# A change to a kernel

A Trainium2 kernel in Tile. Each change is traced through the code before it is run; then its result is given, and at the end why.

## The inputs

From the reference program:

~~~python
D_MODEL = 1024
BATCH = 1
SEQ = 512
DEPTH = 2
GRID_W = 64
CTX_LEN = 256
N_EVEN = (DEPTH + 1) // 2
N_ODD = DEPTH // 2
HEAD_DIM = 64
ATT_HEADS = D_MODEL // (2 * HEAD_DIM)
KV_HEADS = ATT_HEADS // 4
Q_DIM = ATT_HEADS * HEAD_DIM
KV_DIM = KV_HEADS * HEAD_DIM
ATT_COLS = Q_DIM + 2 * KV_DIM
WINDOW = 128
BLOCK = 128
SPAN = BLOCK + 2 * WINDOW
AXIS_DIM = HEAD_DIM // 2
ROPE_BASE = 10000.0
RWKV_N = 64
RWKV_HEADS = D_MODEL // (2 * RWKV_N)
RWKV_DIM = RWKV_HEADS * RWKV_N
DECAY_LORA = 64
ICLR_LORA = 64
GATE_LORA = 128
RWKV_COLS = 3 * RWKV_DIM + DECAY_LORA + ICLR_LORA + GATE_LORA
RWKV_SPLITS = [RWKV_DIM, 2 * RWKV_DIM, 3 * RWKV_DIM,
               3 * RWKV_DIM + DECAY_LORA, 3 * RWKV_DIM + DECAY_LORA + ICLR_LORA]
IN_COLS = ATT_COLS + RWKV_COLS
FOURIER_GROUPS = 4
D_FF = 4 * D_MODEL
N_MOD = 6
NORM_EPS = 1e-6
GN_EPS = 64e-5
NEG_INF = -1e30
kernel_name = "hybrid_swa_rwkv7_fnet_dit"
_drawn_inputs = setup_inputs
def setup_inputs(seed: int = 0) -> dict:
    key = jax.random.key(seed)
    ks = iter(jax.random.split(key, 40))
    nrm = lambda shape, s: jax.random.normal(next(ks), shape, jnp.float32) * s
    uni = lambda shape: jax.random.uniform(next(ks), shape, jnp.float32, 0.0, 0.6)
    D = D_MODEL
    return {
        "x": nrm((BATCH, SEQ, D), 1.0),
        "c": nrm((BATCH, D), 1.0),
        "ctx": nrm((BATCH, CTX_LEN, D), 1.0),
        "c_ctx": nrm((D,), 1.0),
        "ada_w": nrm((DEPTH, D, N_MOD * D), 0.5 * D ** -0.5),
        "ada_b": nrm((DEPTH, N_MOD * D), 0.01),
        "norm1_g": 1.0 + nrm((DEPTH, D), 0.02),
        "norm2_g": 1.0 + nrm((DEPTH, D), 0.02),
        "mix_w_in": nrm((N_EVEN, D, IN_COLS), D ** -0.5),
        "mix_w_out": nrm((N_EVEN, Q_DIM + RWKV_DIM, D), (Q_DIM + RWKV_DIM) ** -0.5),
        "attn_sink": nrm((N_EVEN, ATT_HEADS), 0.5),
        "shift_mu_prev": uni((N_EVEN, RWKV_COLS)),
        "shift_mu_next": uni((N_EVEN, RWKV_COLS)),
        "decay_w0": nrm((N_EVEN, 2, RWKV_DIM), 0.5),
        "decay_w2": nrm((N_EVEN, 2, DECAY_LORA, RWKV_DIM), 0.1),
        "iclr_a0": nrm((N_EVEN, 2, RWKV_DIM), 0.5),
        "iclr_a2": nrm((N_EVEN, 2, ICLR_LORA, RWKV_DIM), 0.1),
        "gate_g2": nrm((N_EVEN, GATE_LORA, RWKV_DIM), GATE_LORA ** -0.5),
        "key_kk": 0.85 + nrm((N_EVEN, RWKV_DIM), 0.05),
        "key_ka": 1.0 + nrm((N_EVEN, RWKV_DIM), 0.05),
        "bonus_rk": nrm((N_EVEN, RWKV_HEADS, RWKV_N), 0.1),
        "lnx_g": 1.0 + nrm((N_EVEN, RWKV_DIM), 0.02),
        "lnx_b": nrm((N_EVEN, RWKV_DIM), 0.01),
        "fourier_w_out": nrm((N_ODD, D, D), D ** -0.5),
        "mlp_w1": nrm((DEPTH, D, D_FF), D ** -0.5),
        "mlp_w2": nrm((DEPTH, D_FF, D), D_FF ** -0.5),
        "final_g": 1.0 + nrm((D,), 0.02),
    }
def setup_inputs(seed=0):
    import zlib
    import numpy as np
    out = dict(_drawn_inputs(seed))
    spreads = {}
    factors = {'ctx': 3.378,
     'norm1_g': 8.0,
     'norm2_g': 18.454,
     'attn_sink': 8.0,
     'decay_w2': 4.517,
     'key_kk': 200.0,
     'key_ka': 55.536,
     'lnx_g': 200.0,
     'lnx_b': 200.0,
     'final_g': 21.271,
     'decay_w0': 7.11,
     'iclr_a0': 6.245,
     'fourier_w_out': 4.443}
    for name, (base, spread) in spreads.items():
        noise = np.random.default_rng([zlib.crc32(name.encode()), seed]).standard_normal(out[name].shape)
        drawn = base * np.exp(spread * noise) if base else spread * noise
        out[name] = __import__('jax').numpy.asarray(drawn.astype(out[name].dtype))
    for name, factor in factors.items():
        out[name] = (out[name] * factor).astype(out[name].dtype)
    return out
~~~

## The kernel

This version passes the check below. Parts that the changes do not touch are left out, as marked.

~~~python
import numpy as np
import concourse.bass as bass
import concourse.tile as tile
from concourse import mybir
F32 = mybir.dt.float32
F32R = mybir.dt.float32r
AF = mybir.ActivationFunctionType
ALU = mybir.AluOpType
AX = mybir.AxisListType
PSUM = bass.MemoryType.PSUM
DRAM = bass.MemoryType.DRAM
D, T, C = 1024, 512, 256
SGB, STB = 10, 5
# ... lines 14 to 28 left out
NV = _vec_layout()
def V(t, name, i=None, n=1):
    a, b = _VEC[name]
    if i is None:
        return t[:, a:b]
    return t[:, a + i : a + i + n]
# ... lines 35 to 49 left out
        lo, hi = _CST[name]
# ... lines 51 to 81 left out
    for pp in range(128):
# ... lines 83 to 88 left out
def _dft():
# ... lines 90 to 101 left out
    d2 = np.concatenate([C2, S2], 1).reshape(4, 128, 512)
    return cs.astype(np.float32), d2.astype(np.float32)
def host(inp):
# ... lines 105 to 110 left out
    vec = np.zeros((128, NV), np.float32)
    def put(name, a):
        lo, hi = _VEC[name]
# ... lines 114 to 118 left out
    put("fg", col(f["final_g"]))
# ... lines 120 to 131 left out
    put("rk", col(f["bonus_rk"][0].reshape(-1)))
# ... lines 133 to 136 left out
    r["vec"] = vec
    r["cst"] = _consts()
    r["cs"], r["d2"] = _dft()
# ... lines 140 to 143 left out
    colT = lambda w, o: w[:, o : o + 128].T
# ... lines 145 to 149 left out
    tiles = [win[:, rw + o : rw + o + 128] for o in order]
# ... lines 151 to 157 left out
    w1, w2 = f["mlp_w1"], f["mlp_w2"]
    r["w1"] = A(w1.reshape(2, 8, 128, 32, 128).transpose(0, 3, 2, 1, 4).reshape(2, 32, 128, 1024))
    r["w2"] = A(w2.reshape(2, 2, 2, 8, 128, 8, 128).transpose(0, 1, 5, 2, 4, 3, 6).reshape(2, 2, 8, 2, 128, 1024))
    fw = f["fourier_w_out"][0].reshape(4, 256, 8, 128)
    fa = fw[:, :128]
    fb = np.zeros_like(fa)
    fb[:, 1:] = fw[:, :128:-1]
    r["fw"] = A(np.stack([fa, fb]).transpose(3, 2, 0, 1, 4).reshape(8, 128, 1024))
# ... lines 166 to 171 left out
def body(tc, I, out, dbg=None):
    nc = tc.nc
    from contextlib import ExitStack
    es = ExitStack()
    act, dve, pool, pe = nc.scalar, nc.vector, nc.gpsimd, nc.tensor
    const = es.enter_context(tc.tile_pool(name="const", bufs=1))
    wp = es.enter_context(tc.tile_pool(name="wp", bufs=1))
    ps = es.enter_context(tc.tile_pool(name="ps", bufs=1, space=PSUM))
    dr = es.enter_context(tc.tile_pool(name="dr", bufs=1, space=DRAM))
    PSB = {"mm": 3, "rk": 2, "ch": 2, "iv": 1}
    def pst(tag, shape=(128, 512), name="ps"):
        return ps.tile(list(shape), F32, tag=tag, bufs=PSB[tag], name=name)
    vec = const.tile([128, NV], F32, name="vec")
    nc.sync.dma_start(vec, I["vec"])
    NC1 = _CST["cos"][0]
    cst = const.tile([128, NC1], F32, name="cst")
    nc.scalar.dma_start(cst, I["cst"][:, :NC1])
    def K(name):
        a, b = _CST[name]
        return cst[:, a:b]
    ident = K("ident")
    ones1 = K("ones")
    identr = const.tile([128, 128], F32R, name="identr")
    act.copy(identr, ident)
    mSr = const.tile([128, 384], F32R, name="mSr")
    ngt = wp.tile([128, 384], F32, tag="st", bufs=STB, name="ngt")
    nc.scalar.dma_start(ngt, I["cst"][:, _CST["mS"][0] : _CST["mS"][1]])
    act.copy(mSr, ngt)
    pw = const.tile([128, 1], F32, name="pw")
    dve.memset(pw, -0.5)
    adv = const.tile([128, 80], F32, name="adv")
# ... lines 203 to 205 left out
    dve.tensor_tensor(mcf, V(vec, "mup"), V(vec, "mun"), ALU.add)
    dve.tensor_scalar(mcf, mcf, -1.0, 1.0, ALU.mult, ALU.add)
    hb = const.tile([128, 16], F32, name="hb")
    dve.tensor_scalar(hb, vec[:, _VEC["w0"][0] : _VEC["a0"][1]], 0.5, None, ALU.mult)
    kac = const.tile([128, 8], F32, name="kac")
    dve.tensor_scalar(kac[:, 0:4], V(vec, "kka"), -0.5, 1.0, ALU.mult, ALU.add)
    dve.tensor_scalar(kac[:, 4:8], V(vec, "kka"), 0.5, None, ALU.mult)
    sink8 = const.tile([128, 8], F32, name="sink8")
    dve.tensor_scalar(sink8, V(vec, "sink"), 8.0, None, ALU.mult)
    b1 = const.tile([128, 8], F32, name="b1")
    dve.tensor_scalar(b1, V(vec, "adb0", 8, 8), 1.0, None, ALU.add)
    sT = const.tile([128, 8, 2], F32, name="sT")
    sg_ = const.tile([128, 16], F32, name="sg_")
    act.activation(sg_, V(vec, "cc"), AF.Tanh, scale=0.5)
    dve.tensor_scalar(sg_, sg_, 0.5, 0.5, ALU.mult, ALU.add)
    for w in range(2):
# ... lines 222 to 236 stand in the diff
        return r
    def load(ap):
        return [loadh(ap[:, 512 * o : 512 * o + 512]) for o in range(2)]
    def mm3(o, w, k, x, first, last):
        sl = slice(128 * (k % 4), 128 * (k % 4) + 128)
        whi, wlo = w[k // 4][0][:, sl], w[k // 4][1][:, sl]
# ... lines 243 to 263 stand in the diff
        pool.tensor_tensor(rs[:, :nt], ms[:, :nt], pw.to_broadcast([128, nt]), ALU.pow)
        if not bcast:
# ... lines 266 to 272 stand in the diff
    def mod_split(pool_, x, rb, a, b, hi, lo, n, pg="E"):
        t = h2(pg, shape=(128, n), name="ht")
        dve.scalar_tensor_tensor(t, x, a, rb, ALU.mult, ALU.mult)
        act.activation(hi, t, AF.Identity, bias=b)
        dve.scalar_tensor_tensor(lo, t, b, hi, ALU.add, ALU.subtract)
    def mark(name):
        if dbg is not None and "_marks" in dbg:
            dbg["_marks"].append((int(nc.get_next_instruction_name().split("-")[1]), name))
    def dump(name, ap):
        if dbg and name in dbg:
            nc.sync.dma_start(dbg[name], ap)
    ada_state = {"i": 0}
    NPA = 24
    ad2 = const.tile([128, NPA, 2], F32, name="ad2")
    def ada_bg(upto):
        while ada_state["i"] < upto:
            i = ada_state["i"]
            col = adv[:, i : i + 1]
            for u in range(2):
                st = loadh(I["adaB"][i][:, 512 * u : 512 * u + 512])
                su = sB[:, 512 * u : 512 * u + 512]
                if i < NPA:
                    pool.tensor_tensor(st, st, su, ALU.mult)
                    act.activation(st, st, AF.Identity, accum_out=ad2[:, i, u : u + 1])
                else:
                    dve.tensor_tensor_reduce(st, st, su, 1.0, col if u else V(vec, "adb", i), ALU.mult, ALU.add, col)
            ada_state["i"] += 1
            if i == NPA - 1:
                pool.tensor_tensor(adv[:, :NPA], ad2[:, :, 0], ad2[:, :, 1], ALU.add)
                pool.tensor_tensor(adv[:, :NPA], adv[:, :NPA], V(vec, "adb", 0, NPA), ALU.add)
    p1 = ExitStack()
    H = es.enter_context(tc.tile_pool(name="H", bufs=1, reuse_waits="tile"))
    HB = {"E": 8, "op": 24, "sg": SGB, "ed": 4}
    def h2(tag, dt=F32, shape=(128, 512), name="h2"):
        return H.tile(list(shape), dt, tag=tag, bufs=HB[tag], name=name)
    wpn = [0]
    def wpg(dt=F32, shape=(128, 512), name="wpg"):
        wpn[0] += 1
        return wp.tile(list(shape), dt, tag=("whi", "wlo")[wpn[0] % 2], bufs=3, name=name)
# ... lines 312 to 314 left out
    es0 = ExitStack()
    P0 = es0.enter_context(tc.tile_pool(name="P0", bufs=1, reuse_waits="tile"))
    GRP = 3
    st0, xs, cs_, wg = [], [], [], []
    for g in range(2):
        for i in range(4):
            for k in range(2):
                st = h2("op", name="st0")
                nc.sync.dma_start(st, I["adaA"][g, i][:, 512 * k : 512 * k + 512])
                st0.append(st)
        if g == 0:
            for k in range(8):
                t = h2("sg", name=f"x{k}")
                nc.sync.dma_start(t, I["xT"][k])
                xs.append(t)
    mark("ada0")
    bc = lambda c, n: c.unsqueeze(2).to_broadcast([128, n, 2])
    def arow(w, n, pt, pa, mats):
        for k in range(8):
            pe.matmul(pa[0:2, 0 : 128 * n], sT[:, k, :], mats[k], start=(k == 0), stop=(k == 7))
        row = h2("op", shape=(2, 128 * n), name="row")
        act.copy(row, pa[0:2, 0 : 128 * n])
        for u in range(n):
            pe.transpose(pt[:, w, u, :], row[:, 128 * u : 128 * u + 128], ident[0:2, 0:2])
    def aab(pt, j, n):
        js = slice(j, j + n)
        dve.tensor_tensor(AB0[:, js, 0:2], pt[:, 0], bc(V(vec, "adb0", j, n), n), ALU.add)
        dve.tensor_tensor(AB0[:, js, 2:4], pt[:, 1], bc(b1[:, js], n), ALU.add)
        dve.tensor_tensor(AB0[:, js, 2:4], AB0[:, js, 2:4], bc(V(vec, "n1g0", j, n), n), ALU.mult)
    pt = pst("iv", (128, 2, 4, 2))
    arow(0, 4, pt, pst("ch"), st0[0:8])
    rbx = norm_rows(P0, xs, T, "rk", "op")
    arow(1, 4, pt, pst("ch"), st0[8:16])
    aab(pt, 0, 4)
    for m in range(GRP):
        w = []
        for st in load(I["win"][m]):
            hi = P0.tile([128, 512], F32R, tag="gh", bufs=2 * GRP, name="gh")
            lo = P0.tile([128, 512], F32R, tag="gl", bufs=2 * GRP, name="gl")
            act.copy(hi, st)
            dve.tensor_tensor(lo, st, hi, ALU.subtract)
            w.append((hi, lo))
        wg.append(w)
    for k in range(8):
        t = P0.tile([128, C], F32, name=f"c{k}")
        nc.sync.dma_start(t, I["cT"][k])
        cs_.append(t)
    adaT = []
    sC = P0.tile([128, 1024], F32, name="sC")
    for i in range(8):
        if i == 4:
            for w, t in ((0, sB), (1, sC)):
                nc.sync.dma_start(t, I["crow"][:, 1024 * w : 1024 * w + 1024].to_broadcast([128, 1024]))
                sr = P0.tile([128, 1024], F32, tag="jk", bufs=2, name="sr")
                act.activation(sr, t, AF.Tanh, scale=0.5)
                dve.tensor_scalar(sr, sr, 0.5, 0.5, ALU.mult, ALU.add)
                dve.tensor_tensor(t, sr, t, ALU.mult)
        st = P0.tile([128, 1024], F32, tag="st0", bufs=6, name="st0")
        nc.sync.dma_start(st, I["adaM"][i] if i < 4 else I["adaT"][i - 4])
        adaT.append(st)
# ... lines 375 to 380 left out
        hi, lo = h2("op", F32R, name="hhi"), h2("op", F32R, name="hlo")
# ... lines 382 to 389 left out
        hi, lo = (t[:, j % 2, :] for t in hct[j // 2])
        h = cs_[j]
        pool.tensor_tensor(h, h, rbc, ALU.mult)
        act.activation(h, h, AF.Identity, scale=AB0[:, j, 3:4], bias=AB0[:, j, 1:2])
# ... lines 394 to 415 left out
    pt = pst("iv", (128, 2, 2, 2))
# ... lines 417 to 440 left out
    P = p1.enter_context(tc.tile_pool(name="P", bufs=1, reuse_waits="tile"))
    def z3(name="z3", dt=F32, shape=(128, TC)):
        return P.tile(list(shape), dt, tag="z3", bufs=5, name=name)
    def p4(shape, name="p4", dt=F32):
        return P.tile(list(shape), dt, tag="p4", bufs=2, name=name)
    def cpg(name, shape=(128, 512)):
        return P.tile(list(shape), F32, tag="cp", bufs=7, name=name)
# ... lines 448 to 478 left out
    def key(hp, pl, pc):
# ... lines 480 to 483 left out
        act.activation(kr, k, AF.Copy, scale=V(vec, "kkk", hp))
        sq = z3("sq")
# ... lines 486 to 516 left out
    def lora(hp):
        mark(f"lora{hp}")
        L_ = h2("sg", F32R, (128, 2, 256), f"LW{hp}")
        st = wp.tile([128, 2, 256], F32, tag="st", bufs=STB, name="lwst")
        nc.sync.dma_start(st, I["lw"][hp])
        hi = wp.tile([128, 2, 256], F32R, tag="whi", bufs=3, name="lwhi")
# ... lines 523 to 546 left out
    def prep(i):
# ... lines 548 to 551 left out
        for d in range(2):
# ... lines 553 to 570 left out
            for c in range(2):
# ... lines 572 to 574 left out
                else:
                    if c == 0:
                        p2 = h2("ed", shape=(128, 2, 4, 64), name="pr")
# ... lines 578 to 605 left out
    def chunkmats(i, o):
# ... lines 607 to 609 left out
        o.AB = [P.tile([128, 2, 4, 2, 64], F32, tag="ab", bufs=6, name="ab") for d in range(2)]
        o.ED, o.NAT = [{}, {}], [{}, {}]
        for j in range(2):
            for d in range(2):
                c = j if d == 0 else 1 - j
                if lat:
                    ed = h2("sg", shape=(128, 4, 2, 64), name="ed")
# ... lines 617 to 654 left out
    def inverse(i, o):
# ... lines 656 to 684 left out
        pp = P.tile([128, 128], F32, tag="pp", bufs=1, name="pp")
# ... lines 686 to 749 left out
    def chain_step(i, j, o, vp):
        mark(f"chain{i}")
        cc = (j, 1 - j)
        last = i == 5 and j == 1
# ... lines 754 to 773 left out
        zs = cpg("zs", (128, 4, 2, 64))
# ... lines 775 to 832 left out
    def stp(shape=(128, 512), name="st"):
        return wp.tile(list(shape), F32, tag="st", bufs=STB, name=name)
# ... lines 835 to 856 left out
    def attv(pl, pc):
# ... lines 858 to 861 left out
        for kv in range(2):
            a, b = (0, 64) if kv == 0 else (64, 0)
            kst, k2 = z3("kst", F32R), z3("k2", F32R)
            for kf, o, n in kfz[0]:
                sl = slice(o, o + n)
# ... lines 867 to 896 left out
        act.activation(zg, zg, AF.Tanh, scale=0.5)
# ... lines 898 to 901 left out
    at = {}
    def span(b):
        return max(b - 1, 0), min(b + 1, 3)
    def attn1(b):
        mark("attn1")
        if not att:
            att.extend(h2("E", name=f"att{j}") for j in range(4))
        qb = wpg(name="qb")
        nc.sync.dma_start(qb.rearrange("p (j q) -> p j q", j=4), qd[b])
        t0, t1 = span(b)
        nk = (t1 - t0 + 1) * 128
        mofs = (t0 - (b - 1)) * 128
        Qst, Q2 = [], []
        for kv in range(2):
# ... lines 916 to 919 left out
            dve.tensor_tensor(q2[a : a + 64, :], qb[a : a + 64, :], qs[a : a + 64, :], ALU.subtract)
            pool.memset(q2[o : o + 64, :].bitcast(F32), 0.0)
            Qst.append(qs)
            Q2.append(q2)
        mx = P.tile([128, 8, 2], F32, tag="mx", bufs=2, name="mx")
        for kv in range(2):
            a = 64 * kv
            for j in range(4):
                h = 4 * kv + j
                js = slice(128 * j, 128 * j + 128)
                sl, sc = pst("mm"), pst("mm")
                ks = slice(C + 128 * t0, C + 128 * t0 + nk)
                pe.matmul(sl[:, :nk], Qst[kv][:, js], Kst[kv][:, ks], start=True, stop=False)
                pe.matmul(sl[:, :nk], Q2[kv][a : a + 64, js], K2[kv][a : a + 64, ks], start=False, stop=True)
                pe.matmul(sc[:, :C], Qst[kv][:, js], Kst[kv][:, 0:C], start=True, stop=False)
                pe.matmul(sc[:, :C], Q2[kv][a : a + 64, js], K2[kv][a : a + 64, 0:C], start=False, stop=True)
                scr = wp.tile([128, 512], F32, tag="st", bufs=STB, name="scr")
                dve.tensor_tensor_reduce(scr[:, :nk], sl[:, :nk], mS[:, mofs : mofs + nk], 1.0, -3.0e38, ALU.add, ALU.max, mx[:, h, 0:1])
# ... lines 938 to 943 left out
        dve.tensor_tensor(esk, sink8, nm, ALU.subtract)
        act.activation(esk, esk, AF.Exp, scale=0.125)
        dve.tensor_scalar(nm, nm, -1.0, None, ALU.mult)
        pt = pst("mm")
        pe.transpose(pt[0:8, 0:128], nm, ident)
        mh = P.tile([8, 128], F32R, tag="mh", bufs=1, name="mh")
        ml = P.tile([8, 128], F32R, tag="ml", bufs=1, name="ml")
        act.copy(mh, pt[0:8, 0:128])
        dve.tensor_tensor(ml, pt[0:8, 0:128], mh, ALU.subtract)
# ... lines 953 to 956 left out
        at[b] = (Qst, Q2, esk)
    def attn2(b):
        mark("attn2")
        Qst, Q2, esk = at.pop(b)
        t0, t1 = span(b)
        po = pst("mm")
        keyt = [C + 128 * t for t in range(t0, t1 + 1)] + [0, 128]
        edge = [1 if t == b - 1 else 2 if t == b + 1 else 0 for t in range(t0, t1 + 1)] + [0, 0]
        accs = [None, None]
        for i, (kt, eg) in enumerate(zip(keyt, edge)):
            pts = []
            for kv in range(2):
                p = pst("mm")
                pe.matmul(p, Kst[kv][:, kt : kt + 128], Qst[kv], start=True, stop=False)
                pe.matmul(p, K2[kv][:, kt : kt + 128], Q2[kv], start=False, stop=not eg)
                if eg:
                    ng = mSr[:, 256 * (2 - eg) : 256 * (2 - eg) + 128].unsqueeze(1).to_broadcast([128, 4, 128])
                    pe.matmul(p, identr, ng, start=False, stop=True)
                pT = stp(name="pT")
                act.activation(pT, p, AF.Exp, scale=0.125)
                pts.append(pT)
                if accs[kv] is None:
# ... lines 979 to 983 left out
        pd = pst("mm")
        for kv in range(2):
            for j in range(4):
                h = 4 * kv + j
                pe.matmul(pd[:, h : h + 1], accs[kv][:, 128 * j : 128 * j + 128], ones1, start=True, stop=True)
# ... lines 989 to 991 left out
        pb = pst("mm")
        for j in range(4):
            for kv in range(2):
                h = 4 * kv + j
                pe.matmul(pb[64 * kv : 64 * kv + 64, 128 * j : 128 * j + 128], den[:, h : h + 1].to_broadcast([128, 64]), ident, start=True, stop=True)
        rb = stp(name="rb")
        act.copy(rb, pb)
        for j in range(4):
            js = slice(128 * j, 128 * j + 128)
            dve.tensor_tensor(att[j][:, 128 * b : 128 * b + 128], po[:, js], rb[:, js], ALU.mult)
    bond = dr.tile([4, 128, 4, 128], F32, name="bond")
    def bonus(w):
        mark("bonus")
        k, v, r = (page(kd, w, stp) for kd in ("k", "v", "r"))
        for hp in range(4):
            dve.scalar_tensor_tensor(r[:, hp, :], r[:, hp, :], V(vec, "rk", hp), k[:, hp, :], ALU.mult, ALU.mult)
        p = pst("mm", (128, 4, 128))
# ... lines 1009 to 1016 stand in the diff
        dve.tensor_tensor(lo, src, hi, ALU.subtract)
        return hi, lo
    def outhalf(m, half, ins):
        w = split_w([loadh(I["wout"][m][:, 512 * half : 512 * half + 512])])
        p = pst("mm")
        for k in range(4):
            mm3(p, w, k, ins[k], k == 0, k == 3)
        return p
    x1_ = []
    ah = []
    def outA(ms):
        mark("outprojA")
        if not ah:
            ah.extend(halves(att[j]) for j in range(4))
        for m in ms:
            xo = h2("sg", name="xo")
            nc.sync.dma_start(xo, I["xT"][m])
            p = outhalf(m, 0, ah)
            dve.scalar_tensor_tensor(xo, p, adv[:, m : m + 1], xo, ALU.mult, ALU.add)
            x1_.append(xo)
    rws = []
    g2 = []
    def read(w):
        mark("read")
        if not rws:
            rws.extend((hq("rwhi"), hq("rwlo")) for hp in range(4))
            g2.append(cpg("g2"))
            nc.sync.dma_start(g2[0], I["g2"])
# ... lines 1045 to 1048 left out
        pcn = pst("rk", (128, 4, 128))
        pe.matmul(pcn.rearrange("p h t -> p (h t)"), K("cent"), y[w].rearrange("p h t -> p (h t)"), start=True, stop=True)
# ... lines 1051 to 1053 left out
        act.activation(y2, pcn, AF.Square)
        pvv = pst("ch")
        for hp in range(4):
            pe.matmul(pvv[:, 2 * hp : 2 * hp + 2], y2[:, hp, :], K("hind"), start=True, stop=True)
# ... lines 1058 to 1060 left out
        pool.tensor_tensor(vr, vs, pw.to_broadcast([128, 8]), ALU.pow)
        pbv = pst("rk", (128, 4, 128))
        for hp in range(4):
            for hh in range(2):
                pe.matmul(pbv[64 * hh : 64 * hh + 64, hp, :], vr[:, 2 * hp + hh : 2 * hp + hh + 1].to_broadcast([128, 64]), ident, start=True, stop=True)
        p = pst("ch", (128, 4, 128))
        for hp in range(4):
            pe.matmul(p[:, hp, :], g2[0][:, 128 * hp : 128 * hp + 128], zg, start=True, stop=True)
        for hp in range(4):
            dve.scalar_tensor_tensor(yc[:, hp, :], yc[:, hp, :], V(vec, "lng", hp), pbv[:, hp, :], ALU.mult, ALU.mult)
            dve.scalar_tensor_tensor(yc[:, hp, :], yc[:, hp, :], V(vec, "lnb", hp), bon[:, hp, :], ALU.add, ALU.add)
        dve.tensor_tensor(yc, yc, p, ALU.mult)
        sl = slice(128 * (w - 2), 128 * (w - 1))
        for hp in range(4):
            act.copy(rws[hp][0][:, sl], yc[:, hp, :])
            dve.tensor_tensor(rws[hp][1][:, sl], yc[:, hp, :], rws[hp][0][:, sl], ALU.subtract)
    late = []
    ADM = range(9, 20)
    def tile_(m, post, ctx=True):
        pr = inproj(m, ctx)
        if m > 4:
            ada_bg(min(ada_state["i"] + (2 if m in ADM else 1), 24))
        while late:
            late.pop(0)()
        late.append(lambda: post(*pr))
    O = {}
    PC, PI, PS = 0, 0, 0
    def pri(n):
        return tc.high_priority(offset=n) if n else ExitStack()
# ... lines 1090 to 1098 left out
    for hp in range(4):
        tile_(1 + hp, lambda pl, pc, hp=hp: key(hp, pl, pc))
        late.append(lambda hp=hp: lora(hp))
    tile_(5, lambda pl, pc: vproj(0, pl, pc))
    late.append(lambda: stage(0))
    late.append(lambda: invert(0))
# ... lines 1105 to 1108 left out
    def flush():
        while late:
            late.pop(0)()
# ... lines 1112 to 1121 left out
    late.append(lambda: stage(1))
    rope_tables()
    late.append(lambda: invert(1))
# ... lines 1125 to 1132 left out
    for i in range(6):
# ... lines 1134 to 1138 left out
                chain_step(i, j, O[i], vp)
        if i < 3:
            stage(i + 3)
            invert(i + 3)
        for f in fill[i]:
            f()
        del O[i]
        ada_bg(14 + 2 * i)
    for w in (2, 5):
        read(w)
    ada_bg(24)
    for j in range(4):
        dump(f"att{j}", att[j])
    mark("outproj")
# ... lines 1153 to 1164 stand in the diff
        p = outhalf(m, 1, rws)
        dve.scalar_tensor_tensor(x1_[m], p, adv[:, m : m + 1], x1_[m], ALU.mult, ALU.add)
        x1.append(x1_[m])
        scaled(x1[m], 0, m)
# ... lines 1169 to 1174 stand in the diff
        return Q.tile(list(shape), dt, tag="zq", bufs=34, name=name)
    def tq(name, shape=(128, 512)):
        return h2("E", shape=shape, name=name)
# ... lines 1178 to 1187 stand in the diff
            pr = [tq("wb") for u in range(2)]
            for u in range(2):
                b = adv[:, sh + 4 * u : sh + 4 * u + 4].unsqueeze(2).to_broadcast([128, 4, 128])
# ... lines 1191 to 1198 stand in the diff
            pb = pst("rk")
            pe.matmul(pb[:, 0:1], pr[0][:, 0:128], ones1, start=True, stop=True)
# ... lines 1201 to 1207 stand in the diff
            mod_split(Q, xs[k], rb, AM[:, ai, k : k + 1], adv[:, sh + k : sh + k + 1], hi, lo, T)
            hs.append((hi, lo))
        mark(f'mlp{l}')
        for half in range(2):
# ... lines 1212 to 1218 stand in the diff
                    act.activation(r, r, AF.Relu, bias=gs[f][1])
                else:
                    w = split_w(load(I["w1"][l, 16 * half + f]))
                    p = pst("mm")
                    for k in range(8):
                        mm3(p, w, k, hs[k], k == 0, k == 7)
                    act.activation(r, p, AF.Relu)
                s = tq("s")
                act.activation(s, r, AF.Square)
                hi, lo = zq("zhi"), zq("zlo")
                act.copy(hi, s)
                dve.tensor_tensor(lo, s, hi, ALU.subtract)
# ... lines 1231 to 1240 stand in the diff
                xn = xt("xn")
                dve.scalar_tensor_tensor(xn, p, adv[:, gt + m : gt + m + 1], xs[m], ALU.mult, ALU.add)
                nx.append(xn)
                if half == 1:
                    nxt(xn, m)
            xs = nx
        return xs
    fou = {}
    def pre_fourier(x, m):
        if m == 0:
            later_A(1, 40, "n1g1")
            cst_st = Q.tile([128, 512], F32, name="cs")
            nc.sync.dma_start(cst_st, I["cs"])
            cshi, cslo = zq("cshi"), zq("cslo")
            act.copy(cshi, cst_st)
            dve.tensor_tensor(cslo, cst_st, cshi, ALU.subtract)
            fou["cs"] = cshi, cslo
            fou["B"] = []
            for gp in range(2):
                p = pst("ch", (128, 2, 256))
                for gi in range(2):
                    for k in range(2):
                        c = 32 + 4 * gp + 2 * gi + k
                        pe.matmul(p[:, gi, :], adv[:, c : c + 1].to_broadcast([128, 128]), cst_st[:, 256 * k : 256 * k + 256], start=k == 0, stop=k == 1)
# ... lines 1265 to 1307 stand in the diff
        for w in range(2):
            o = pp[0][:, 0:258] if w == 0 else pp[1][:, 0:256]
            for t in range(4):
                a = [x_[:, g % 2, 128 * w : 128 * w + 128] for x_ in AB[t, g // 2]]
                m = [x_[:, 0:258] if w == 0 else x_[:, 256:512] for x_ in d2[t]]
                pe.matmul(o, a[0], m[0], start=t == 0, stop=False)
                pe.matmul(o, a[0], m[1], start=False, stop=False)
                pe.matmul(o, a[1], m[0], start=False, stop=t == 3)
        u1 = zq("u1hi", shape=(128, 258)), zq("u1lo", shape=(128, 258))
        u2 = zq("u2", shape=(128, 2, 256))
        u2 = u2[:, 0, :], u2[:, 1, :]
        for u, p_, n in ((u1, pp[0], 258), (u2, pp[1], 256)):
# ... lines 1320 to 1332 stand in the diff
        pe.matmul(px[0:4, 0:258], lo, m[0], start=False, stop=t == 3)
    uxh, uxl = zq("uxh", shape=(4, 258)), zq("uxl", shape=(4, 258))
    act.copy(uxh, px[0:4, 0:258])
    dve.tensor_tensor(uxl, px[0:4, 0:258], uxh, ALU.subtract)
    fx = []
    for i in range(2):
        fxh, fxl = zq("fxh", shape=(4, 512)), zq("fxl", shape=(4, 512))
        fst = wp.tile([4, 512], F32, tag="st", bufs=STB, name="fst")
        nc.sync.dma_start(fst, I["fwx"][:, 512 * i : 512 * i + 512])
        act.copy(fxh, fst)
        dve.tensor_tensor(fxl, fst, fxh, ALU.subtract)
# ... lines 1344 to 1355 stand in the diff
        fxh, fxl = fx[m // 4]
# ... lines 1357 to 1383 stand in the diff
def kernel(**inputs):
    import concourse.bacc as bacc
    from concourse.bass_utils import run_bass_kernel_spmd
    arrays = host(inputs)
    nc = bacc.Bacc("TRN2", target_bir_lowering=False, num_devices=1)
    I = {k: nc.dram_tensor(k + "_in", a.shape, F32, kind="ExternalInput").ap() for k, a in arrays.items()}
    out = nc.dram_tensor("y_out", _OUT, F32, kind="ExternalOutput").ap()
    with tile.TileContext(nc, schedule_with_timeline_sim=True) as tc:
        body(tc, I, out)
    res = run_bass_kernel_spmd(nc, [{k + "_in": a for k, a in arrays.items()}], core_ids=[0])
    y = res.results[0]["y_out"]
    return np.ascontiguousarray(y.reshape(D, T).T)[None]
~~~

## The check

Each version is built for the chip and then run in the instruction-level simulator with its race detector on. The run must end, and the outputs must be finite and agree with the reference within bounds. A version can fail by a data race, a semaphore race, a deadlock, NaN or inf, wrong values, a read of memory that it has not written, or a refusal by the build. The simulator fills memory that was never written with NaN and refuses most reads of bytes that still belong to an earlier tile. Tile gives a tile its slot at its first write; tiles of one tag take their slots in the order in which the code first writes them, while other ready work may be reordered; a deadlock over slots is found when the kernel is built.

## Change 1, to the kernel above

~~~diff
--- before.py
+++ after.py
@@ -222,15 +222,20 @@
         dve.tensor_tensor(sT[:, :, w], sg_[:, 8 * w : 8 * w + 8], V(vec, "cc", 8 * w, 8), ALU.mult)
     sB = const.tile([128, 1024], F32, name="sB")
     dmae = [nc.sync, nc.scalar]
+    def hq(name):
+        return h2("op", F32R, name=name)
     def loadh(ap):
         st = wp.tile([128, 512], F32, tag="st", bufs=STB, name="st")
         nc.sync.dma_start(st, ap)
         return st
-    def split_w(parts):
+    def split_w(parts, op=False):
         r = []
         for st in parts:
-            hi = wp.tile([128, 512], F32R, tag="whi", bufs=3, name="whi")
-            lo = wp.tile([128, 512], F32R, tag="wlo", bufs=3, name="wlo")
+            if op:
+                hi, lo = hq("whi"), hq("wlo")
+            else:
+                hi = wp.tile([128, 512], F32R, tag="whi", bufs=3, name="whi")
+                lo = wp.tile([128, 512], F32R, tag="wlo", bufs=3, name="wlo")
             act.copy(hi, st)
             dve.tensor_tensor(lo, st, hi, ALU.subtract)
             r.append((hi, lo))
@@ -243,21 +248,29 @@
         pe.matmul(o, whi, x[0], start=first, stop=False)
         pe.matmul(o, whi, x[1], start=False, stop=False)
         pe.matmul(o, wlo, x[0], start=False, stop=last)
+    NI = {}
+    def after(key):
+        return tc.issue_after(NI[key].ins) if key else ExitStack()
     def norm_rows(pool_, xs, n, tag, pg="E", pt="E", eng=None, bcast=True):
-        acc = None
-        for k in range(8):
-            sq = h2(pt, shape=(128, n), name="sq")
-            act.activation(sq, xs[k], AF.Square)
-            if acc is None:
-                acc = sq
-            else:
-                a2 = h2(pt, shape=(128, n), name="sqa")
-                (eng or dve).tensor_tensor(a2, acc, sq, ALU.add)
-                acc = a2
+        if isinstance(xs, dict):
+            acc = [xs.pop("a"), xs.pop("q")]
+        else:
+            acc = None
+            for k in range(8):
+                sq = h2(pt, shape=(128, n), name="sq")
+                act.activation(sq, xs[k], AF.Square)
+                if acc is None:
+                    acc = sq
+                else:
+                    a2 = h2(pt, shape=(128, n), name="sqa")
+                    (eng or dve).tensor_tensor(a2, acc, sq, ALU.add)
+                    acc = a2
+            acc = [acc]
         nt = n // 128
         p1 = pst(tag)
         for i in range(nt):
-            pe.matmul(p1[:, i : i + 1], acc[:, 128 * i : 128 * i + 128], ones1, start=True, stop=True)
+            for j, a in enumerate(acc):
+                NI["p1"] = pe.matmul(p1[:, i : i + 1], a[:, 128 * i : 128 * i + 128], ones1, start=j == 0, stop=j == len(acc) - 1)
         ms = pool_.tile([128, 4], F32, tag="ms", bufs=2, name="ms")
         dve.tensor_scalar(ms[:, :nt], p1[:, :nt], 1.0 / D, 1e-6, ALU.mult, ALU.add)
         rs = pool_.tile([128, 4], F32, tag="rs", bufs=2, name="rs")
@@ -266,7 +279,7 @@
             return rs
         p2 = pst(tag)
         for i in range(nt):
-            pe.matmul(p2[:, 128 * i : 128 * i + 128], rs[:, i : i + 1].to_broadcast([128, 128]), ident, start=True, stop=True)
+            NI["p2"] = pe.matmul(p2[:, 128 * i : 128 * i + 128], rs[:, i : i + 1].to_broadcast([128, 128]), ident, start=True, stop=True)
         rb = h2(pg, shape=(128, n), name="rb")
         act.copy(rb, p2[:, :n])
         return rb
@@ -1009,8 +1022,6 @@
         pe.matmul(p.rearrange("p h t -> p (h t)"), K("blk"), r.rearrange("p h t -> p (h t)"), start=True, stop=True)
         dve.tensor_tensor(v, v, p, ALU.mult)
         nc.sync.dma_start(bond[w - 2], v)
-    def hq(name):
-        return h2("op", F32R, name=name)
     def halves(src):
         hi, lo = hq("mhi"), hq("mlo")
         act.copy(hi, src)
@@ -1153,12 +1164,24 @@
     def later_A(i, sc, g):
         dve.scalar_tensor_tensor(AM[:, i, :], adv[:, sc : sc + 8], 1.0, V(vec, g), ALU.add, ALU.mult)
     US = []
+    SQ = {}
+    SQP = []
+    def squares(x, k):
+        sq = SQP[0].tile([128, 512], F32, tag="sqa" if k == 0 else "sq", bufs=1 if k == 0 else 2, name="sq") if SQP else h2("E", name="sq")
+        act.activation(sq, x, AF.Square)
+        if k == 0:
+            SQ["a"] = sq
+        elif k == 7:
+            SQ["q"] = sq
+        else:
+            dve.tensor_tensor(SQ["a"], SQ["a"], sq, ALU.add)
     def scaled(x, ai, k):
         a = AM[:, ai, k : k + 1]
         hi, lo = hq("uhi"), hq("ulo")
         act.activation(hi, x, AF.Copy, scale=a)
         dve.scalar_tensor_tensor(lo, x, a, hi, ALU.mult, ALU.subtract)
         US.append((hi, lo))
+        squares(x, k)
     later_A(0, 16, "n2g0")
     x1 = []
     for m in range(8):
@@ -1169,6 +1192,7 @@
     p1.close()
     p2 = ExitStack()
     Q = p2.enter_context(tc.tile_pool(name="Q", bufs=1, reuse_waits="tile"))
+    SQP.append(Q)
     def xt(name):
         return h2("sg", name=name)
     def zq(name, dt=F32R, shape=(128, 512)):
@@ -1178,10 +1202,15 @@
     for m in range(8):
         dump(f"x1_{m}", x1[m])
     NG = 3
+    PF = 3
+    AXE = 1
+    IA = (None, "p1", "p2")
+    IB = 2
     def mlp(l, xs, ai, sh, gt, nxt):
         mark(f'mlp{l}norm')
         us = US[:]
         US.clear()
+        rb = norm_rows(Q, SQ, T, "rk")
         gs = []
         for f in range(NG):
             st = load(I["w1"][l, f])
@@ -1191,8 +1220,9 @@
                 pool.tensor_tensor(pr[u].rearrange("p (k c) -> p k c", k=4), st[u].rearrange("p (k c) -> p k c", k=4), b, ALU.mult)
             w = split_w(st)
             p = pst("ch" if f < 2 else "iv")
-            for k in range(8):
-                mm3(p, w, k, us[k], k == 0, k == 7)
+            with after(IA[f]):
+                for k in range(8):
+                    mm3(p, w, k, us[k], k == 0, k == 7)
             pool.tensor_tensor(pr[0], pr[0], pr[1], ALU.add)
             for n in (256, 128):
                 pool.tensor_tensor(pr[0][:, 0:n], pr[0][:, 0:n], pr[0][:, n : 2 * n], ALU.add)
@@ -1201,7 +1231,6 @@
             wb = Q.tile([128, 1], F32, tag="wbs", bufs=NG, name="wbs")
             act.copy(wb, pb[:, 0:1])
             gs.append((p, wb))
-        rb = norm_rows(Q, xs, T, "rk")
         hs = []
         for k in range(8):
             hi, lo = hq("hhi"), hq("hlo")
@@ -1212,7 +1241,7 @@
             zs = []
             for f in range(16):
                 if l == 0:
-                    ada_bg(24 + 28 * half + f)
+                    ada_bg(24 + max(0, 32 * half + f - 3) * 56 // 60)
                 r = tq("r")
                 if half == 0 and f < NG:
                     dve.tensor_tensor(r, gs[f][0], rb, ALU.mult)
@@ -1231,10 +1260,14 @@
                 zs.append((hi, lo))
             nx = []
             for m in range(8):
+                if l == 1 and half == 1 and m == 6:
+                    ws = [wk for kh in range(2) for wk in split_w(load(I["w2"][l, half, 7, kh]), True)]
+                if l == 1 and half == 1 and m == 7:
+                    return last(ws, zs, xs[m], adv[:, gt + m : gt + m + 1])
                 p = pst("mm")
                 for kh in range(2):
                     if l == 0:
-                        ada_bg(40 + 28 * half + 12 * (2 * m + kh + 1) // 16)
+                        ada_bg(24 + (32 * half + 13 + 2 * m + kh) * 56 // 60)
                     w = split_w(load(I["w2"][l, half, m, kh]))
                     for k in range(8):
                         mm3(p, w, k, zs[8 * kh + k], kh == 0 and k == 0, kh == 1 and k == 7)
@@ -1265,43 +1298,66 @@
                 t = tq("Bc", (128, 2, 256))
                 act.copy(t, p)
                 fou["B"].append(t)
+            fou["d2"] = []
+        if 1 <= m <= 4:
+            st = loadh(I["d2"][m - 1])
+            hi, lo = hq("d2hi"), hq("d2lo")
+            act.copy(hi, st)
+            dve.tensor_tensor(lo, st, hi, ALU.subtract)
+            fou["d2"].append((hi, lo))
+        if 5 <= m <= 6:
+            fou["w", m - 5] = fw_load(m - 5)
         scaled(x, 1, m)
+    def fw_load(m):
+        st = load(I["fw"][m])
+        wa, wb = h2("ed", name="wa"), h2("ed", name="wb")
+        pool.tensor_tensor(wa, st[0], st[1], ALU.add)
+        dve.scalar_tensor_tensor(wb, st[0], K("onez"), st[1], ALU.mult, ALU.subtract)
+        return wa, wb
+    def fw_split(m):
+        r = []
+        for st in fou["w", m]:
+            hi, lo = zq("fwhi"), zq("fwlo")
+            act.copy(hi, st)
+            dve.tensor_tensor(lo, st, hi, ALU.subtract)
+            r.append((hi, lo))
+        fou["ws", m] = r
     x2 = mlp(0, x1, 0, 8, 24, pre_fourier)
     for m in range(8):
         dump(f"x2_{m}", x2[m])
     mark('fourier')
     later_A(2, 64, "n2g1")
-    rs = norm_rows(Q, x2, T, "rk", bcast=False)
+    rs = norm_rows(Q, SQ, T, "rk", bcast=False)
     hs = US[:]
     US.clear()
     cshi, cslo = fou["cs"]
     AB = {}
-    for t in range(4):
-        for gp in range(2):
-            p = pst(("mm", "ch")[(2 * t + gp) % 5 > 2], (128, 2, 256))
-            for gi in range(2):
-                g = 2 * gp + gi
-                for k in range(2):
-                    hi, lo = hs[2 * g + k]
-                    sl = slice(128 * t, 128 * t + 128)
-                    ch, cl = cshi[:, 256 * k : 256 * k + 256], cslo[:, 256 * k : 256 * k + 256]
-                    pe.matmul(p[:, gi, :], hi[:, sl], ch, start=k == 0, stop=False)
-                    pe.matmul(p[:, gi, :], hi[:, sl], cl, start=False, stop=False)
-                    pe.matmul(p[:, gi, :], lo[:, sl], ch, start=False, stop=k == 1)
+    for gp in range(2):
+        for t in range(4):
+            p = pst(("mm", "mm", "mm", "ch", "ch", "iv", "mm", "mm")[4 * gp + t], (128, 2, 256))
+            with after("p1" if 4 * gp + t >= IB else None):
+                for gi in range(2):
+                    g = 2 * gp + gi
+                    for k in range(2):
+                        hi, lo = hs[2 * g + k]
+                        sl = slice(128 * t, 128 * t + 128)
+                        ch, cl = cshi[:, 256 * k : 256 * k + 256], cslo[:, 256 * k : 256 * k + 256]
+                        pe.matmul(p[:, gi, :], hi[:, sl], ch, start=k == 0, stop=False)
+                        pe.matmul(p[:, gi, :], hi[:, sl], cl, start=False, stop=False)
+                        pe.matmul(p[:, gi, :], lo[:, sl], ch, start=False, stop=k == 1)
             hi, lo = zq("abhi", shape=(128, 2, 256)), zq("ablo", shape=(128, 2, 256))
             ab = tq("ab", (128, 2, 256))
             dve.scalar_tensor_tensor(ab.rearrange("p a b -> p (a b)"), p.rearrange("p a b -> p (a b)"), rs[:, t : t + 1], fou["B"][gp].rearrange("p a b -> p (a b)"), ALU.mult, ALU.add)
             act.copy(hi, ab)
             dve.tensor_tensor(lo, ab, hi, ALU.subtract)
             AB[t, gp] = (hi, lo)
-    d2 = []
+    d2 = fou["d2"]
+    ax = zq("ax", shape=(128, 4, 2, 4))
     for t in range(4):
-        st = tq("d2")
-        nc.scalar.dma_start(st, I["d2"][t])
-        hi, lo = hq("d2hi"), hq("d2lo")
-        act.copy(hi, st)
-        dve.tensor_tensor(lo, st, hi, ALU.subtract)
-        d2.append((hi, lo))
+        for gp in range(2):
+            for i in range(2):
+                (act if AXE else pool).tensor_copy(ax[:, t, i, 2 * gp : 2 * gp + 2], AB[t, gp][i][:, :, 128]) if not AXE else act.copy(ax[:, t, i, 2 * gp : 2 * gp + 2], AB[t, gp][i][:, :, 128])
+    fw_split(0)
     U = []
     for g in range(4):
         pp = pst("mm"), pst("mm")
@@ -1320,13 +1376,14 @@
             act.copy(u[0], p_[:, :n])
             dve.tensor_tensor(u[1], p_[:, :n], u[0], ALU.subtract)
         U.append((u1, u2))
+        if g == 1:
+            fw_split(1)
+        if g >= 2 and g < PF:
+            fou["w", g] = fw_load(g)
+            fw_split(g)
     px = pst("mm")
-    ax = zq("ax", shape=(128, 4, 2, 4))
     for t in range(4):
         hi, lo = ax[:, t, 0, :], ax[:, t, 1, :]
-        for gp in range(2):
-            act.copy(hi[:, 2 * gp : 2 * gp + 2], AB[t, gp][0][:, :, 128])
-            act.copy(lo[:, 2 * gp : 2 * gp + 2], AB[t, gp][1][:, :, 128])
         m = [x_[:, 0:258] for x_ in d2[t]]
         pe.matmul(px[0:4, 0:258], hi, m[0], start=t == 0, stop=False)
         pe.matmul(px[0:4, 0:258], hi, m[1], start=False, stop=False)
@@ -1344,12 +1401,13 @@
         fx.append((fxh, fxl))
     x3 = []
     for m in range(8):
-        st = load(I["fw"][m])
-        wa, wb = tq("wa"), tq("wb")
-        pool.tensor_tensor(wa, st[0], st[1], ALU.add)
-        dve.scalar_tensor_tensor(wb, st[0], K("onez"), st[1], ALU.mult, ALU.subtract)
-        w = split_w([wa, wb])
-        pp, pq = pst("mm"), pst("mm")
+        if m + PF < 8:
+            fou["w", m + PF] = fw_load(m + PF)
+            fw_split(m + PF)
+        w = fou["ws", m]
+        pq, pp = pst("mm"), pst("mm")
+        for g in range(4):
+            mm3(pq[:, 0:256], w, 4 + g, U[g][1], g == 0, g == 3)
         for g in range(4):
             mm3(pp[:, 0:258], w, g, U[g][0], g == 0, False)
         ms = slice(128 * (m % 4), 128 * (m % 4) + 128)
@@ -1357,27 +1415,67 @@
         pe.matmul(pp[:, 0:258], fxh[:, ms], uxh, start=False, stop=False)
         pe.matmul(pp[:, 0:258], fxh[:, ms], uxl, start=False, stop=False)
         pe.matmul(pp[:, 0:258], fxl[:, ms], uxh, start=False, stop=True)
-        for g in range(4):
-            mm3(pq[:, 0:256], w, 4 + g, U[g][1], g == 0, g == 3)
         gt = adv[:, 48 + m : 49 + m]
         qg = tq("qg", (128, 256))
         act.activation(qg, pq[:, 0:256], AF.Copy, scale=gt)
+        xr = x2[m]
+        pool.tensor_tensor(xr[:, 1:256], xr[:, 1:256], qg[:, 1:256], ALU.subtract)
+        pool.tensor_tensor(xr[:, 257:512], xr[:, 257:512], qg[:, 255:0:-1], ALU.add)
         xn = xt("x3")
-        dve.scalar_tensor_tensor(xn[:, 0:256], pp[:, 0:256], gt, x2[m][:, 0:256], ALU.mult, ALU.add)
-        dve.scalar_tensor_tensor(xn[:, 256:512], pp[:, 256:0:-1], gt, x2[m][:, 256:512], ALU.mult, ALU.add)
-        pool.tensor_tensor(xn[:, 1:256], xn[:, 1:256], qg[:, 1:256], ALU.subtract)
-        pool.tensor_tensor(xn[:, 257:512], xn[:, 257:512], qg[:, 255:0:-1], ALU.add)
+        dve.scalar_tensor_tensor(xn[:, 0:256], pp[:, 0:256], gt, xr[:, 0:256], ALU.mult, ALU.add)
+        dve.scalar_tensor_tensor(xn[:, 256:512], pp[:, 256:0:-1], gt, xr[:, 256:512], ALU.mult, ALU.add)
         x3.append(xn)
         scaled(xn, 2, m)
     for m in range(8):
         dump(f"x3_{m}", x3[m])
-    x4 = mlp(1, x3, 2, 56, 72, lambda x, m: None)
-    mark('final')
-    rb = norm_rows(Q, x4, T, "rk")
-    for m in range(8):
-        o = tq("o")
-        dve.scalar_tensor_tensor(o, x4[m], V(vec, "fg", m), rb, ALU.mult, ALU.mult)
-        dmae[m % 2].dma_start(out[m], o)
+    ys = []
+    def pre_final(x, m):
+        squares(x, m)
+        y = h2("op", name="y")
+        act.activation(y, x, AF.Copy, scale=V(vec, "fg", m))
+        ys.append(y)
+    def last(ws, zs, x, gt):
+        mark('final')
+        acc = SQ.pop("a")
+        for t0, n in PARTS:
+            c = slice(t0, t0 + n)
+            p = pst("mm")
+            for k in range(16):
+                with after({FA: "f1", FB: "f2"}.get(k) if t0 else None):
+                    mm3(p[:, :n], ws[k // 8 * 2 : k // 8 * 2 + 2], k % 8, [z[:, c] for z in zs[k]], k == 0, k == 15)
+            dve.scalar_tensor_tensor(x[:, c], p[:, :n], gt, x[:, c], ALU.mult, ALU.add)
+            sq = tq("sq", (128, n))
+            act.activation(sq, x[:, c], AF.Square)
+            nt = n // 128
+            p1 = pst("rk")
+            for i in range(nt):
+                for j, a in enumerate((acc[:, t0 + 128 * i : t0 + 128 * i + 128], sq[:, 128 * i : 128 * i + 128])):
+                    NI["f1"] = pe.matmul(p1[:, i : i + 1], a, ones1, start=j == 0, stop=j == 1)
+            ms = Q.tile([128, 4], F32, tag="ms", bufs=2, name="ms")
+            dve.tensor_scalar(ms[:, :nt], p1[:, :nt], 1.0 / D, 1e-6, ALU.mult, ALU.add)
+            rs = Q.tile([128, 4], F32, tag="rs", bufs=2, name="rs")
+            pool.tensor_tensor(rs[:, :nt], ms[:, :nt], pw.to_broadcast([128, nt]), ALU.pow)
+            pr = pst("rk")
+            for i in range(nt):
+                NI["f2"] = pe.matmul(pr[:, 128 * i : 128 * i + 128], rs[:, i : i + 1].to_broadcast([128, 128]), ident, start=True, stop=True)
+            rb = tq("rb", (128, n))
+            act.copy(rb, pr[:, :n])
+            g = 512 // n
+            for q in range(8 // g):
+                o = tq("o", (128, g, n))
+                for i in range(g):
+                    m = g * q + i
+                    if m == 7:
+                        dve.scalar_tensor_tensor(o[:, i, :], x[:, c], V(vec, "fg", m), rb, ALU.mult, ALU.mult)
+                    elif m in PLM:
+                        pool.tensor_tensor(o[:, i, :], ys[m][:, c], rb, ALU.mult)
+                    else:
+                        dve.tensor_tensor(o[:, i, :], ys[m][:, c], rb, ALU.mult)
+                dmae[q % 2].dma_start(out[g * q : g * q + g, :, c].rearrange("m p t -> p m t"), o)
+    PARTS = ((0, 256), (256, 256))
+    FA, FB = 6, 10
+    PLM = (0, 2, 4)
+    mlp(1, x3, 2, 56, 72, pre_final)
     p2.close()
     es.close()
 _OUT = (8, 128, T)
~~~

### Trace

1. Hunks in order.
- `hq` moves to the top. `split_w` gains `op`, drawing from tag `op` instead of `whi`/`wlo`.
- `after`/`NI` add order edges on PE. `norm_rows` accepts a dict and accumulates two operands per column of an `rk` bank.
- `squares` is added: tag `E` first, later Q tags `sqa` (1) and `sq` (2). `scaled` calls it.
- In `mlp` the norm comes first, `ada_bg` is repaced, and there is a final-column path `last`.
- `pre_fourier` loads d2 into `op` and two fourier weights into `ed`.
- The DFT loop is gp-major with new PSUM tags. `ax` is filled earlier, and `fw` is prefetched three deep in `zq`.
- The x3 update order changes. The final norm and output run in two halves of 256 columns.

2. Names. `hq` calls `h2`, which is defined later in `body`, but the first call to `hq` comes after it. `last`, `PARTS`, `FA`, `FB` and `PLM` are all bound before `mlp(1, ...)`. In `mlp(0)` the guard `l == 1` keeps `last` untouched. `chain_step` has its own local `last`. Nothing is unbound.

3. Does the sum of squares cover all eight tiles? For k=0, `SQ["a"] = sq`. For k=1..6, `dve.tensor_tensor(SQ["a"], SQ["a"], sq, ALU.add)` adds in place, elementwise on identical ranges. For k=7, `SQ["q"]`. `norm_rows` pops both and issues start at j=0 and stop at j=1 per column i. The Trainium skill's page on PSUM says that a start clears the bits of the whole bank × quadrants. Column i=1's start therefore must not fall between i=0's two matmuls. They are written one after the other to one bank on one engine. Column 0's group is complete before column 1 starts, and its data stays when the bits are cleared. The sum is sound.

4. Which norm consumes which sums? The outproj loop fills SQ from x1 and `mlp(0)` pops it. `pre_fourier` fills it from x2 and the fourier norm pops it. `scaled(xn, 2, m)` fills it from x3 and `mlp(1)` pops it. `pre_final` fills only k=0..6, and `last` pops `a` and adds its own square of x4[7]. With `sqa` at one buffer, each new k=0 write comes after the matmuls that read the previous one, in code order. `sq` at two buffers holds `q` plus nothing newer before the norm. No cycle.

5. Tag `E` (8). During outproj, `att` was last read by `halves` in `outA`. `a` and rotating `sq` fit. In `mlp(0)`: a, q, rb, then two `wb` per f, at most five. With B: rb is dead by half 1, and B is two. In `last`, part 0 uses sq, rb and four `o` tiles. Part 1's six wait only on finished reads and output DMAs. Fits.

6. Tag `op` (24), the tightest suspicion.
- Outproj: `rws` 8 + US 16 = 24, as before.
- `mlp(0)` half 1, m loop: `hs` was last read at f=15. US grows to 16 and d2 adds 8, which is 24 exactly.
- Fourier: US 16 dies after the DFT, while d2 8 lives until the px matmuls. In the m loop, x3's US takes 16.
- `mlp(1)`: us 16, with d2 dead, so 8 are free for four `hs` pairs. The rest wait for us, whose matmuls precede in code.
- End: y for m=0..5 is 6, ws is 2 × 2 × 2 = 8, then y 6 makes 15.
All within 24.

7. Tag `zq` (34).
- Half 1 of `mlp(0)`: zs 32 + cs 2 = 34.
- Fourier: cs 2 + AB 16 = 18, ax 19, `fw_split(0)` 23. g=0 and g=1 add 6 → 29 (27 once cs is released), `fw_split(1)` 31.
- AB[.,0] dies after g=1, because the `ax` copies now precede it, so 31 − 8 = 23. g=2 → 26, `fw_split(2)` → 30, g=3 → 33.
- After px: U 12 + ws 12 = 24, ux 2, fx 4 → 30. m=0 loads index 3 → 34, exactly full. m=1 needs four slots, and ws0's last readers are m=0's matmuls, written before them.
The count stops at 34.

8. Tag `ed` (4): `fw_load(0)` and `(1)` fill it at m=5,6. `fw_split(0)` and `(1)` read them before `fw_load(2)` at g=2. Later, load and split alternate. `st` (5) needs two at a time for ws, since each pair is read at once.

9. Is each `adv` column ready? `24 + (32*half+13+2m+kh)*56//60`: half 0, m=0 gives 24 + 12 = 36, and the gate needs 24..31. Half 1, m=0 gives 66, while `later_A(1, 40)` needs up to 47 and B needs 32..39. The last call is 24 + 60·56//60 = 80, exactly all columns. `later_A(2, 64)`, 48.., 56.. and 72.. come afterwards. Monotone; no unwritten column is read.

10. PSUM in the DFT: mm ×3, ch ×2, iv, mm ×2. Evacuation needs `rs`, which comes from the norm's `rk` bank. The first two tiles have no edge; index 2 onward goes behind `p1`, written earlier, whose operands do not depend on the DFT. In `mlp`, f=1 is behind `p1` and f=2 behind `p2`, both earlier in code. In `last`, part 1's k=6 is behind part 0's `f1` and k=10 behind `f2`, and neither needs part 1. The edges all point backward.

11. Fourier values. `pq` first with `w, 4 + g` picks w[1] = wb; `pp` picks wa. `ws` is stored as [wa, wb] pairs. x2 takes −qg on 1..255 and +qg reversed on 257..511, then pp·gt is added: the same sum, reassociated. `x2[m]` has no later reader. The d2 index m−1 covers 0..3. `ax` receives `AB[t, gp][i][:, :, 128]` for i=0 and 1, after AB is written. Pool touches SBUF only in these lines.

12. `last`. For k=0..7, `ws[0:2]`; for k=8..15, `ws[2:4]`, and `k % 8` indexes w[0] or w[1]. The rhs is sliced to 256 columns, as is p. With g=2, q=0..3 gives m=0..7, and m=7 uses x times fg. `ys` holds 0..6, each already scaled by fg. The store goes to `out[2q:2q+2, :, c]` as p, m, t; on the SBUF side partitions stay in dim 0. Pool writes o[:,0] and DVE o[:,1], disjoint halves, both before the DMA. x[:, 256:] is still x3-plus-half when part 1 reads it, since part 0 writes only 0..255.

13. Space: Q gains `sqa` 2 KiB and `sq` 4 KiB. zq is 68 KiB, H is 46 × 2 = 92 KiB and wp is 22 KiB, with cs 2 KiB, so about 190 KiB plus constants. NV and the width of cst are in lines left out, so the total against about 208 KiB cannot be formed. The visible constants are small: sB 4 KiB, mSr 1.5 KiB, identr 0.5 KiB.

14. Weighing: no fault was found. The riskiest access is the prefetched `fw_split(m + PF)` in `zq`, which fills the 34th slot. It closes because the U and px matmuls, the last readers of AB and `ax`, are written before the m loop. Residual doubt lies in the unseen space total and the exactly full tags. The forecast is a pass.

Verdict before the run: it passes the check (chance of passing: 85 in 100).

### Result

The version passed the check.

## Why change 1 passed

A near version deadlocked:

~~~text
DeadlockException: Deadlock detected!
Tile fwlo_10353 (needed by I-10355, InstTensorTensor from kernel.py::1290) is waiting for a slot of tag 'zq' of pool 'Q' (bufs=34); all of that tag's slots are held by abhi_10090, abhi_10109, abhi_10128, abhi_10147, abhi_10166, abhi_10185, abhi_10204, abhi_10223, ablo_10091, ablo_10110, ablo_10129, ablo_10148, ablo_10167, ablo_10186, ablo_10205, ablo_10224, fwhi_10229, fwhi_10233, fwhi_10303, fwhi_10307, fwhi_10352, fwlo_10230, fwlo_10234, fwlo_10304, fwlo_10308, u1hi_10263, u1hi_10296, u1hi_10337, u1lo_10264, u1lo_10297, u1lo_10338, u2_10265, u2_10298, u2_10339.
[cut]
~~~

From that version to this one (the hunks that bear on the fault; 13 others are left out):

~~~diff
--- before.py
+++ after.py
@@ -1304,13 +1336,14 @@
         for t in range(4):
             p = pst(("mm", "mm", "mm", "ch", "ch", "iv", "mm", "mm")[4 * gp + t], (128, 2, 256))
-            for gi in range(2):
-                g = 2 * gp + gi
-                for k in range(2):
-                    hi, lo = hs[2 * g + k]
-                    sl = slice(128 * t, 128 * t + 128)
-                    ch, cl = cshi[:, 256 * k : 256 * k + 256], cslo[:, 256 * k : 256 * k + 256]
-                    pe.matmul(p[:, gi, :], hi[:, sl], ch, start=k == 0, stop=False)
-                    pe.matmul(p[:, gi, :], hi[:, sl], cl, start=False, stop=False)
-                    pe.matmul(p[:, gi, :], lo[:, sl], ch, start=False, stop=k == 1)
+            with after("p1" if 4 * gp + t >= IB else None):
+                for gi in range(2):
+                    g = 2 * gp + gi
+                    for k in range(2):
+                        hi, lo = hs[2 * g + k]
+                        sl = slice(128 * t, 128 * t + 128)
+                        ch, cl = cshi[:, 256 * k : 256 * k + 256], cslo[:, 256 * k : 256 * k + 256]
+                        pe.matmul(p[:, gi, :], hi[:, sl], ch, start=k == 0, stop=False)
+                        pe.matmul(p[:, gi, :], hi[:, sl], cl, start=False, stop=False)
+                        pe.matmul(p[:, gi, :], lo[:, sl], ch, start=False, stop=k == 1)
             hi, lo = zq("abhi", shape=(128, 2, 256)), zq("ablo", shape=(128, 2, 256))
             ab = tq("ab", (128, 2, 256))
@@ -1320,4 +1353,9 @@
             AB[t, gp] = (hi, lo)
     d2 = fou["d2"]
+    ax = zq("ax", shape=(128, 4, 2, 4))
+    for t in range(4):
+        for gp in range(2):
+            for i in range(2):
+                (act if AXE else pool).tensor_copy(ax[:, t, i, 2 * gp : 2 * gp + 2], AB[t, gp][i][:, :, 128]) if not AXE else act.copy(ax[:, t, i, 2 * gp : 2 * gp + 2], AB[t, gp][i][:, :, 128])
     fw_split(0)
     U = []
~~~

The place most likely to break is tag `zq` (34 slots) at `fw_split(g)` with g = 2, inside the `for g in range(4)` loop.

The near version filled `ax` after that loop. Its copies still had to read `AB[t, gp][0]` and `AB[t, gp][1]`, so none of the 16 `abhi`/`ablo` tiles could be released. Its message lists those 16, nine `u1hi`/`u1lo`/`u2` tiles, eight `fwhi`/`fwlo` tiles of the first two splits, and `fwhi_10352`: 34. `fwlo_10353` is the 35th. The whole third split would need 16 + 9 + 12 = 37.

In this version `ax = zq("ax", shape=(128, 4, 2, 4))` and its copies stand before `fw_split(0)`. The U matmuls of g = 0 and 1 are then the last readers of the eight `AB[t, 0]` tiles. At the third split the count is 1 + 8 + 9 + 12 = 30, and g = 3 makes 33. After `px` it is 12 (U) + 12 (`ws`) + 2 (`ux`) + 4 (`fx`) = 30, and the m = 0 prefetch fills 34.

The rule is that tiles of a tag take slots in the order in which the code first writes them, as the check's text says, and a slot returns only after its tile's last use, which for these `zq` tiles is a read.

On a chip. No chip run of this version is shown, and a pass in the simulator leaves that open.

The trace in hindsight. The forecast was right. Step 7 decided it. Its 31, 23, 30, 33 and 34 recount correctly, and it names the reason: "because the `ax` copies now precede it".

Step 12 is false in "Pool writes o[:,0] and DVE o[:,1]". `PLM = (0, 2, 4)` leaves out m = 6, so at q = 3 DVE writes both halves. The halves stay disjoint.

Step 14 names the m-loop prefetch as riskiest, while the near version stopped at the third split inside the g loop, which step 7 had counted.

Step 13 rested on left-out lines (NV and the width of `cst`). The pass settles that the build found the space and that the full tags `op` and `zq` cause no deadlock.

To carry over. When a change prefetches tiles into a nearly full tag, count the live tiles at each new first write. Look for a late small copy that keeps a whole group of old tiles alive across it.
